# Two-layer trunk with S5, gated LRU and memory cross-attention

A Trainium2 kernel in Tile, and a series of changes to it. Each change is traced through the code, then its result is given.

The kernel builds one long list of weight steps and walks it in `run`: each pass runs the hooks of index `i`, then the callbacks due at `self.step`, then `mm_step(i)` on the PE, and it prepares weights for later steps. Operands are split into a high and a low F32R part, and each product in `mm_step` is three matmuls accumulated in PSUM; evacuations, normalisation (`rstd`) and operand preparation are queued with `at` and `hook`. The S5 scan, the two attentions and the LRU setup are generators that `run_side` advances while the Vector and Scalar engines have time to spare. The large tiles `A` and `B` hold the operands; during S5 the `B` slot holds `X0`, whose last 4000 columns (`tail`) serve as scratch for several purposes. Accesses to one tile are ordered as the code issues them, and a tile's slot is handed on after its last access.

## The inputs

The reference program's inputs, by name, type and shape:

~~~text
x: float32 [1, 256, 4096]
mem: float32 [1, 256, 4096]
w_in: float32 [2, 4096, 8192]
w_kv: float32 [2, 4096, 2048]
w_out: float32 [2, 4096, 4096]
pre_norm: float32 [2, 4096]
post_norm: float32 [2, 4096]
mem_norm: float32 [2, 4096]
s5_lam_re: float32 [1, 192, 64]
s5_lam_im: float32 [1, 192, 64]
s5_log_step: float32 [1, 192]
s5_b_re: float32 [1, 192, 64, 16]
s5_b_im: float32 [1, 192, 64, 16]
s5_c_re: float32 [1, 192, 16, 64]
s5_c_im: float32 [1, 192, 16, 64]
s5_d: float32 [1, 3072]
s5_w_glu: float32 [1, 3072, 3072]
s5_b_glu: float32 [1, 3072]
lru_conv_w: float32 [1, 4, 3072]
lru_conv_b: float32 [1, 3072]
lru_w_a: float32 [1, 12, 256, 256]
lru_b_a: float32 [1, 12, 256]
lru_w_x: float32 [1, 12, 256, 256]
lru_b_x: float32 [1, 12, 256]
lru_lam: float32 [1, 3072]
~~~

## The kernel

This version passes the check below. Parts that the changes do not touch are left out, as marked.

~~~python
from collections import deque
from contextlib import ExitStack
import numpy as np
import concourse.bass as bass
import concourse.tile as tile
from concourse import mybir
from concourse._compat import with_exitstack
from concourse.masks import make_identity
F32 = mybir.dt.float32
F32R = mybir.dt.float32r
I32 = mybir.dt.int32
AF = mybir.ActivationFunctionType
ALU = mybir.AluOpType
PSUM = bass.MemoryType.PSUM
DRAM = bass.MemoryType.DRAM
D = 4096
T = 256
E = 3072
XA = 1024
EPS = 1e-6
KD = D // 128
KE = E // 128
KX = XA // 128
NT = 96
BT = 48
TH = T // 2
MAGIC = 12582912.0
SM = {}
_o = 0
for _n, _w in (("pre", 2 * KD), ("post", 2 * KD), ("memg", 2 * KD), ("d", KE), ("bglu", KE),
               ("cw", 4 * KE), ("cb", KE), ("ba", KE), ("bx", KE), ("lam", KE)):
    SM[_n] = (_o, _w)
    _o += _w
SM_W = _o
def size(ap):
    n = 1
    for s in ap.shape[1:]:
        n *= s
    return n
class Trunk:
    def __init__(self, ctx, tc, I, out):
        self.tc, self.nc, self.I, self.out = tc, tc.nc, I, out
        self.ctx = ctx
        self.pe_t = self.dve_t = self.act_t = 0.0
        self.pieces = deque()
        self.due = {}
        self.hooks = {}
        self.step = -6
        self.side = deque()
        self.steps = []
        self.done = set()
        self.fine = False
        self.late = 0
    def _dve(self, c):
        self.dve_t += c
    def tt(self, out, a, b, op):
        self._dve(1.04 * size(out) + 70)
        self.nc.vector.tensor_tensor(out=out, in0=a, in1=b, op=op)
    def add(self, out, a, b):
        self.tt(out, a, b, ALU.add)
    def sub(self, out, a, b):
        self.tt(out, a, b, ALU.subtract)
    def mul(self, out, a, b):
        self.tt(out, a, b, ALU.mult)
    def stt(self, out, a, s, b, op0, op1):
        self._dve(1.04 * size(out) + 130)
        self.nc.vector.scalar_tensor_tensor(out=out, in0=a, scalar=s, in1=b, op0=op0, op1=op1)
    def ts(self, out, a, s1, op0, s2=None, op1=None):
        self._dve(0.55 * size(out) + 70)
        if op1 is None:
            self.nc.vector.tensor_scalar(out=out, in0=a, scalar1=s1, scalar2=None, op0=op0)
        else:
            self.nc.vector.tensor_scalar(out=out, in0=a, scalar1=s1, scalar2=s2, op0=op0, op1=op1)
    def vcopy(self, out, a):
        self._dve(0.7 * size(out) + 70)
        self.nc.vector.tensor_copy(out=out, in_=a)
    def recip(self, out, a):
        self._dve(7 * size(out) + 70)
        self.nc.vector.reciprocal(out=out, in_=a)
    def act(self, out, a, f=AF.Identity, **kw):
        self.act_t += 0.86 * size(out) + 110
        self.nc.scalar.activation(out=out, in_=a, func=f, **kw)
    def acopy(self, out, a):
        self.act_t += 0.86 * size(out) + 110
        self.nc.scalar.copy(out=out, in_=a)
    def mm(self, out, lhsT, rhs, start, stop, cost):
        self.pe_t += cost
        self.nc.tensor.matmul(out, lhsT=lhsT, rhs=rhs, start=start, stop=stop)
    def dma(self, out, in_):
        out, in_ = (a.bitcast(F32) if a.dtype == F32R else a for a in (out, in_))
        self.nc.sync.dma_start(out=out, in_=in_)
    def fill(self):
        if self.pieces:
            self.pieces.popleft()()
    def at(self, k, fn):
        self.due.setdefault(max(k, self.step + self.late), deque()).append(fn)
    def hook(self, i, fn):
        self.hooks.setdefault(i, []).append(fn)
    def setup(self):
        tc, ctx = self.tc, self.ctx
        P = lambda name, bufs, **kw: ctx.enter_context(tc.tile_pool(name=name, bufs=bufs, **kw))
        self.cpool = P("const", 1)
        self.wraw = P("wraw", 3)
        self.whi = P("whi", 6)
        self.wlo = P("wlo", 6)
        self.big = P("big", 1)
        self.ev = P("ev", 3)
        self.stp = P("st", 2)
        self.ps_acc = P("psacc", 4, space=PSUM)
        self.ps_x = P("psx", 3, space=PSUM)
        self.ps_m = P("psm", 1, space=PSUM)
        self.pm = self.ps_m.tile([128, 2, T], F32, name="pm")
        self.dram = P("dram", 1, space=DRAM)
        dt = lambda n, s, d=F32: self.dram.tile(s, d, name=n, tag=n)
        self.uF = dt("uF", [KE, 128, T])
        self.uHL = dt("uHL", [2, E, T])
        self.gF = dt("gF", [KE, 128, T])
        self.gHL = dt("gHL", [2, KE, 128, T])
        self.sil = dt("sil", [KE, 128, T])
        self.hs = dt("hs", [KE, 128, T])
        self.og = dt("og", [KD, 128, T])
        self.h1 = dt("h1", [KD, 128, T])
        self.qd = [dt(f"qd{i}", [KX, 128, T]) for i in range(2)]
        self.sq = [dt(f"sqd{i}", [KX, 128, T]) for i in range(2)]
        self.kd = [dt(f"kd{i}", [KX, 128, T]) for i in range(2)]
        self.vd = [dt(f"vd{i}", [2, 128, XA]) for i in range(2)]
        c = self.cpool
        self.sm = c.tile([128, SM_W], F32, name="sm")
        self.ones = c.tile([128, 128], F32, name="ones")
        self.ident = c.tile([128, 128], F32, name="ident")
        self.n4sp = c.tile([128, KE], F32, name="n4sp")
        self.acc = c.tile([128, 2, T], F32, name="acc")
        self.rbx = c.tile([128, T], F32, name="rbx")
        self.rbm = c.tile([128, T], F32, name="rbm")
        self.colm = c.tile([128, 2], F32, name="colm")
        self.nc.vector.memset(self.ones, 1.0)
        make_identity(self.nc, self.ident)
    def small(self, name, i, n=1):
        o, w = SM[name]
        return self.sm[:, o + i:o + i + n]
    def acc_square(self, src, first):
        sq = self.stp.tile([128, 2, T], F32, name="sq", tag="sq", bufs=1)
# ... lines 143 to 147 left out
    def rstd(self, rb, col, when, then=None):
        nc = self.nc
        st = {}
        def s0():
            ps = self.pm[:, 0, :]
            st["ps"] = ps
            for n in range(2):
                for j in range(2):
                    self.mm(ps[:, n:n + 1], self.acc[:, j, n * 128:n * 128 + 128], self.ones[:, 0:1],
                            j == 0, j == 1, 100)
        def s1():
            v = self.stp.tile([128, 8], F32, name="nv", tag="nv", bufs=2)
            st["v"] = v
            self.ts(v[:, 0:2], st["ps"][:, 0:2], 1.0 / D, ALU.mult, EPS, ALU.add)
            self.act(v[:, 2:4], v[:, 0:2], AF.Sqrt)
            self.act_t += 2700
        def s2():
            v = st["v"]
            self.recip(v[:, 4:6], v[:, 2:4])
            self.mul(v[:, 6:8], v[:, 4:6], v[:, 4:6])
            self.mul(v[:, 6:8], v[:, 6:8], v[:, 0:2])
            self.ts(v[:, 6:8], v[:, 6:8], -0.5, ALU.mult, 1.5, ALU.add)
            self.mul(col, v[:, 4:6], v[:, 6:8])
            dg = self.ev.tile([128, T], F32, name="dg", tag="e1")
            st["dg"] = dg
            for n in range(2):
                self.ts(dg[:, n * 128:n * 128 + 128], self.ident, col[:, n:n + 1], ALU.mult)
        def s3():
            ps = self.pm[:, 0, :]
            st["ps2"] = ps
            for n in range(2):
                self.mm(ps[:, n * 128:n * 128 + 128], self.ones, st["dg"][:, n * 128:n * 128 + 128],
                        True, True, 220)
        def s4():
            self.vcopy(rb, st["ps2"])
            if then is not None:
                then()
        for i, f in enumerate((s0, s1, s2, s3, s4)):
            self.at(when + i, f)
    def prep(self, src, gain, layer, dst, ks, square=False, last=False, rb=None, col=None):
        st = self.stp.tile([128, 2, T], F32, name="st", tag="st")
# ... lines 189 to 199 left out
        return go
    def prep_phase(self, start, src, gain, layer, dst, square=False, rb=None, col=None, spacing=1):
        def load(c):
            if c >= KD // 2:
                return
            f = self.prep(src, gain, layer, dst(), (2 * c, 2 * c + 1), square, c == KD // 2 - 1, rb, col)
            def go():
                f()
                load(c + 2)
            self.hook(start + c * spacing, go)
        self.hook(start - 3, lambda: load(0))
        self.hook(start - 2, lambda: load(1))
    def add_phase(self, w, nm, ks, operand, evac, mc=4, kc=2, vproj=False, ready=lambda kg: True):
        nkg = len(ks) // kc
        for mg in range(nm // mc):
            grp = {}
            for kg in range(nkg):
                self.steps.append(dict(w=w, idx=mg * nkg + kg, mg=mg, kg=kg, nkg=nkg, grp=grp, mc=mc, kc=kc,
                                       ks=ks[kg * kc:kg * kc + kc], operand=operand, evac=evac, v=vproj,
                                       ready=(lambda mg=mg, kg=kg: mg > 0 or ready(kg))))
    def load_w(self, i):
        if not 0 <= i < len(self.steps):
            return
        s = self.steps[i]
        raw = self.wraw.tile([128, 1024], F32, name="raw", tag="raw")
        self.dma(raw, s["w"][s["idx"]])
        s["raw"] = raw
    def split_w(self, i):
        if not 0 <= i < len(self.steps):
            return
        s = self.steps[i]
        raw = s.pop("raw")
        s["hi"], s["lo"] = [], []
        for h in range(2):
            hi = self.whi.tile([128, 512], F32R, name="hi", tag="hi")
            lo = self.wlo.tile([128, 512], F32R, name="lo", tag="lo")
            s["hi"].append(hi)
            s["lo"].append(lo)
            self.acopy(hi, raw[:, h * 512:h * 512 + 512])
            np_ = 2 if self.fine else 1
            for j in range(np_):
                def piece(j=j, h=h, hi=hi, lo=lo, n=512 // np_):
                    c = slice(j * n, j * n + n)
                    r = slice(h * 512 + j * n, h * 512 + j * n + n)
                    self.sub(lo[:, c], raw[:, r], hi[:, c].bitcast(F32))
                self.pieces.append(piece)
    def mm_step(self, i):
        s = self.steps[i]
        if "custom" in s:
            s["custom"](s)
            return
        hi, lo = s["hi"], s["lo"]
        X = s["operand"]()
        grp, mc, kc = s["grp"], s["mc"], s["kc"]
        if s["kg"] == 0:
            if s["v"]:
                grp["acc"] = [self.ps_acc.tile([128, 512], F32, name="acc", tag="acc") for _ in range(2)]
            else:
                grp["acc"] = [self.ps_acc.tile([128, 2, T], F32, name="acc", tag="acc") for _ in range(mc // 2)]
        for kk, k in enumerate(s["ks"]):
            first = s["kg"] == 0 and kk == 0
            last = s["kg"] == s["nkg"] - 1 and kk == kc - 1
            xh, xl = X[:, 0, k, :], X[:, 1, k, :]
            if s["v"]:
                wh, wl = hi[kk], lo[kk]
                for n in range(2):
                    a = grp["acc"][n]
                    r = slice(n * 128, n * 128 + 128)
                    self.mm(a, xh[:, r], wh, first, False, 217)
                    self.mm(a, xl[:, r], wh, False, False, 217)
                    self.mm(a, xh[:, r], wl, False, last, 217)
            else:
                for m in range(mc):
                    a = grp["acc"][m // 2][:, m % 2, :]
                    h, c = (kk * mc + m) // 4, (kk * mc + m) % 4 * 128
                    wh, wl = hi[h][:, c:c + 128], lo[h][:, c:c + 128]
                    self.mm(a, wh, xh, first and m % 2 == 0, False, 109)
                    self.mm(a, wh, xl, False, False, 109)
                    self.mm(a, wl, xh, False, last and m % 2 == 1, 109)
        if s["kg"] == s["nkg"] - 1:
            acc = grp["acc"]
            if s["v"]:
                for n in range(2):
                    self.at(self.step + 1 + 2 * n, lambda n=n: s["evac"](s["mg"], n, acc[n]))
            else:
                for m in range(mc):
                    self.at(max(self.step + 1, 21) + m, lambda m=m: s["evac"](s["mg"] * mc + m, acc[m // 2][:, m % 2, :]))
        del s["hi"], s["lo"]
    def run_side(self):
        while self.side and self.dve_t < self.pe_t and self.act_t < self.pe_t:
            self.late = 1
            try:
                if next(self.side[0]) == "wait":
                    return
            except StopIteration:
                self.side.popleft()
            finally:
                self.late = 0
    def run(self):
        n = len(self.steps)
        i = -5
        while i < n or self.due or self.side:
            self.step += 1
            for f in self.hooks.pop(i, ()):
                f()
            q = self.due.pop(self.step, None)
            while q:
                q.popleft()()
                self.fill()
                if not q:
                    q = self.due.pop(self.step, None)
            if not 0 <= i < n or self.steps[i]["ready"]():
                if 0 <= i < n:
                    self.mm_step(i)
                self.split_w(i + 2)
                i += 1
                w = i + 4
            else:
                self.pe_t += 2616
                w = -1
            self.dve_t = max(self.dve_t, self.pe_t - 3000)
            self.act_t = max(self.act_t, self.pe_t - 3000)
            self.run_side()
            while self.pieces:
                self.fill()
            self.load_w(w)
    def e(self, tag, dt=F32):
        return self.ev.tile([128, T], dt, name=tag, tag=tag)
    def ev_u0(self, m, ps):
        u, uh, ul = self.e("e1"), self.e("e2", F32R), self.e("e3", F32R)
        self.mul(u, ps, self.rbx)
        self.acopy(uh, u)
        def b():
            self.sub(ul, u, uh.bitcast(F32))
        def c():
            self.dma(self.uF[m], u)
            self.dma(self.uHL[0, m * 128:m * 128 + 128], uh)
            self.dma(self.uHL[1, m * 128:m * 128 + 128], ul)
            self.done.add(("u", m))
        self.at(self.step + 1, b)
        self.at(self.step + 2, c)
    def ev_silu(self, dst):
        def f(m, ps):
            g, sg, o = self.e("e1"), self.e("e2"), self.e("e3")
            self.mul(g, ps, self.rbx)
            self.act(sg, g, AF.Sigmoid)
            self.at(self.step + 1, lambda: self.mul(o, g, sg))
            self.at(self.step + 2, lambda: self.dma(dst[m], o))
        return f
    def ev_row(self, dst, rb):
        def f(m, ps):
            o = self.e("e1")
            self.mul(o, ps, rb)
            self.at(self.step + 2, lambda: self.dma(dst[m], o))
        return f
    def ev_v(self, dst):
        def f(half, n, ps):
            o = self.stp.tile([128, 2, T], F32, name="sq", tag="sq", bufs=1).rearrange("p a b -> p (a b)")
            self.act(o, ps, AF.Identity, scale=self.colm[:, n:n + 1])
            self.dma(dst[n, :, half * 512:half * 512 + 512], o)
        return f
    def put_mixed(self, X, k, y):
        self.acopy(X[:, 0, k, :], y)
        self.at(self.step + 1, lambda: self.sub(X[:, 1, k, :], y, X[:, 0, k, :].bitcast(F32)))
    def ev_glu(self, m, ps):
        st = self.stp.tile([128, 2, T], F32, name="st", tag="st")
# ... lines 366 to 369 left out
        def b():
            self.mul(y, sg, st[:, 0, :])
            self.mul(y, y, st[:, 1, :])
            self.put_mixed(self.B, m, y)
# ... lines 374 to 391 left out
    def boundary_begin(self):
        self.bdctx = ExitStack()
        self.bd = self.bdctx.enter_context(self.tc.tile_pool(name="bd", bufs=3))
        self.bdl = {}
    def boundary_load(self, c):
        if c >= KD // 2:
            return
        o = self.bd.tile([128, 2, T], F32, name="bo", tag="bo", bufs=2)
        x = self.bd.tile([128, 2, T], F32, name="bx", tag="bx", bufs=2)
# ... lines 401 to 404 left out
    def boundary(self):
        self.B = self.big.tile([128, 2, KD, T], F32R, name="Bhn", tag="B")
        rb = self.rbx.unsqueeze(1).to_broadcast([128, 2, T])
        for c in range(KD // 2):
            r = {}
            def f0(c=c, r=r):
                o, x = self.bdl.pop(c)
                h = self.bd.tile([128, 2, T], F32, name="bh", tag="bh", bufs=3)
# ... lines 413 to 415 left out
                self.add(h, h, x)
                self.boundary_load(c + 2)
            def f1(c=c, r=r):
                for j in range(2):
                    k = 2 * c + j
                    self.act(self.B[:, 0, k, :], r["h"][:, j, :], AF.Identity, scale=self.small("pre", KD + k))
                r["sq"] = self.bd.tile([128, 2, T], F32, name="bs", tag="bs", bufs=1)
                self.act(r["sq"], r["h"], AF.Square)
            def f2(c=c, r=r):
                h = r["h"]
                for j in range(2):
                    k = 2 * c + j
                    self.stt(self.B[:, 1, k, :], h[:, j, :], self.small("pre", KD + k),
                             self.B[:, 0, k, :].bitcast(F32), ALU.mult, ALU.subtract)
                if c == 0:
                    self.vcopy(self.acc, r["sq"])
                else:
                    self.add(self.acc, self.acc, r["sq"])
                for j in range(2):
                    self.dma(self.h1[2 * c + j], h[:, j, :])
                if c == KD // 2 - 1:
                    self.rstd(self.rbx2, self.colm2, self.step + 1, then=self.set_rb)
            w = self.step + 1 + 2 * c
            self.at(w, f0)
            self.at(w + 1, f1)
            self.at(w + 2, f2)
    def set_rb(self):
        self.rbx = self.rbx2
        self.bdctx.close()
        self.lru_begin()
    def ev_g1(self, m, ps):
        st = self.stp.tile([128, 2, T], F32, name="st", tag="st")
        self.dma(st[:, 0, :], self.hs[m])
        g, sg = self.e("e1"), self.e("e2")
        self.mul(g, ps, self.rbx)
        self.act(sg, g, AF.Sigmoid)
        def b():
            self.mul(g, g, sg)
            self.mul(g, g, st[:, 0, :])
            self.put_mixed(self.A, m, g)
        self.at(self.step + 1, b)
    def ev_out1(self, m, ps):
        if m == 0:
            self.fin = self.big.tile([128, 2, KD, T], F32, name="Bfin", tag="B")
# ... lines 460 to 480 left out
    def poly(self, p, x, cs):
        self.ts(p, x, cs[0], ALU.mult, cs[1], ALU.add)
        for c in cs[2:]:
            self.mul(p, p, x)
            self.ts(p, p, c, ALU.add)
# ... lines 486 to 560 left out
    def s5(self):
        I, at = self.I, self.at
        es = ExitStack()
        sp = es.enter_context(self.tc.tile_pool(name="s5", bufs=2))
        X0 = self.big.tile([128, 16384], F32, name="Bs5", tag="B")
        XN = BT * 2 * (TH + 1)
        X = X0[:, 0:XN].rearrange("p (n c t) -> p n c t", n=BT, c=2)
        tail = lambda o, n: X0[:, XN + o:XN + o + n]
        cf = sp.tile([128, 7 * NT], F32, name="cf", bufs=1)
        ar, ai, nai, kr, nki, k2r, nk2i = (cf[:, i * NT:(i + 1) * NT] for i in range(7))
        A2 = sp.tile([128, NT, 2, 2], F32, name="A2", bufs=1)
# ... lines 572 to 576 left out
        self.dma(th, I["s5l"][:, 2, :])
        yield "wait"
        yield "wait"
        self.ts(lr, lr, -1e-4, ALU.min)
        yield from self.exp_gen(dt, th, tmp[0:4] + [ki])
# ... lines 582 to 621 left out
        d0s = [sp.tile([128, 128], F32, name=f"d0{i}", tag=f"d0{i}", bufs=1) for i in range(2)]
        for t in d0s:
            self.nc.gpsimd.memset(t, 0.0)
        yield
        st = {}
        def load_h(i):
            if i >= NT // 2 or ("h", i) in st:
                return
            braw = tail(2560 + 512 * (i % 2), 512)
            self.dma(braw, I["s5b"][i])
            stack = sp.tile([128, 2, T], F32R, name="stack", tag="stack")
            src = self.uHL[:, i * 64:i * 64 + 64, :].rearrange("s (j c) t -> s c j t", j=2)
            for s in range(4):
                self.dma(stack[32 * s:32 * s + 32], src[s % 2])
            st["h", i] = [braw, stack, None]
        def split_h(i):
            if i >= NT // 2 or ("h", i) not in st or st["h", i][2] is not None:
                return
            s = st["h", i]
            b = sp.tile([128, 512], F32R, name="bhl", tag="bhl")
            s[2] = b
            self.acopy(b, s[0])
            at(self.step + 1, lambda: self.sub(b[64:128], s[0][64:128], b[64:128].bitcast(F32)))
        def ptmp(n):
            o = 1536 + 512 * (n % 2)
            return (tail(o, 256).rearrange("p (c t) -> p c t", c=2),
                    tail(o + 256, 256).rearrange("p (c t) -> p c t", c=2))
        def x_mm(blk, n):
            i = blk * BT + n
            ps = self.ps_x.tile([128, 2, T], F32, name="psx", tag="x")
            s = st["h", i // 2]
            for c in range(2):
                o = (i % 2) * 256 + c * 128
                self.mm(ps[:, c, :], s[2][:, o:o + 128], s[1][:, i % 2, :], True, True, 109)
            st["x", n] = ps.rearrange("p c (t e) -> p c e t", e=2)
            if i % 2 == 1:
                del st["h", i // 2]
        def x_act(blk, n):
            i = blk * BT + n
            ps = st["x", n]
            p1, p2 = ptmp(n)
            self.act(p1, ps[:, :, 0, :], AF.Identity, scale=ar[:, i:i + 1])
            self.act(p2[:, 0, :], ps[:, 1, 0, :], AF.Identity, scale=nai[:, i:i + 1])
            self.act(p2[:, 1, :], ps[:, 0, 0, :], AF.Identity, scale=ai[:, i:i + 1])
        def x_dve(blk, n):
            ps = st.pop(("x", n))
            p1, p2 = ptmp(n)
            xo = X[:, n, :, 1:]
            self.add(xo, ps[:, :, 1, :], p1)
            self.fill()
            self.add(xo, xo, p2)
        v4 = lambda t: t.rearrange("p (c j m) -> p c j m", c=2, j=4)
        def y_load(ct, part):
            s = st.setdefault(ct, {})
            if part == 0:
                s["craw"] = v4(tail(1536 + 256 * (ct % 2), 256))
                self.dma(s["craw"], I["s5c"][ct])
            elif part == 1:
                s["b2"] = v4(tail(2048 + 256 * (ct % 2), 256))
                self.dma(s["b2"], I["s5b2"][ct])
            else:
                s["u"] = sp.tile([128, T], F32, name="u", tag="u")
                self.dma(s["u"], self.uF[ct])
        def y_coef(ct):
            s = st[ct]
            P = v4(tail(3584, 256))
            Q = v4(sp.tile([128, 256], F32, name="cQ", tag="cQ", bufs=1))
            g = self.nc.gpsimd
            for i, (re, im) in enumerate(((kr, nki), (k2r, nk2i))):
                C = v4(tail(2560 + 512 * (ct % 2) + 256 * i, 256))
                b = lambda v: v[:, 4 * ct:4 * ct + 4].unsqueeze(1).unsqueeze(3).to_broadcast([128, 2, 4, 32])
                g.tensor_tensor(out=P, in0=s["craw"], in1=b(re), op=ALU.mult)
                g.tensor_tensor(out=Q, in0=s["craw"], in1=b(im), op=ALU.mult)
                g.tensor_tensor(out=C[:, 0], in0=P[:, 0], in1=Q[:, 1], op=ALU.add)
                g.tensor_tensor(out=C[:, 1], in0=Q[:, 0], in1=P[:, 1], op=ALU.subtract)
                s["C", i] = C
        def d0_mm(ct):
            s = st[ct]
            d = self.pm[:, 0, 0:32]
            for k in range(2):
                for j in range(4):
                    self.mm(d[32 * j:32 * j + 32], s["b2"][:, k, j, :], s["C", 0][:, k, j, :], k == 0, k == 1, 66)
        def d0_copy(ct):
            d = d0s[ct % 2]
            for j in range(4):
                r = slice(32 * j, 32 * j + 32)
                self.acopy(d[r, r], self.pm[r, 0, 0:32])
        def y_mm(blk, ct):
            s = st[ct]
            c = ct - blk * (BT // 4)
            ps = self.pm[:, 1, :].rearrange("p (e t) -> p e t", e=2)
            s["y"] = ps
            self.done.add(("ym", ct))
            ue = s["u"].rearrange("p (t e) -> p e t", e=2)[:, 0, :]
            self.mm(ps[:, 0, :], d0s[ct % 2], ue, True, False, 218)
            for e in range(2):
                for k in range(2):
                    for j in range(4):
                        self.mm(ps[32 * j:32 * j + 32, e, :], s["C", 1 - e][:, k, j, :],
                                X[:, c * 4 + j, k, e:e + TH], e == 1 and k == 0, k == 1, 74)
        def y_tasks(blk, ct, S):
            s = st.setdefault(ct, {})
            y = tail(256 * (ct % 4), 256)
            w = tail(1024 + 256 * (ct % 2), 256)
            r = {}
            def f3():
                v = lambda t: t.rearrange("p (t e) -> p e t", e=2)
                self.stt(v(y), v(s["u"]), self.small("d", ct), s["y"], ALU.mult, ALU.add)
            def f4():
                self.act(w, y, AF.Square)
                self.act(w, w, AF.Identity, scale=0.044715, bias=self.ones[:, 0:1])
            def f8():
                r["h"] = sp.tile([128, T], F32R, name="gh", tag="gh", bufs=1)
                self.acopy(r["h"], y)
            def f9():
                gl = sp.tile([128, T], F32R, name="gl", tag="gl", bufs=1)
                self.sub(gl, y, r["h"].bitcast(F32))
                self.dma(self.gF[ct], y)
                self.dma(self.gHL[0, ct], r["h"])
                self.dma(self.gHL[1, ct], gl)
                self.done.add(("g", ct))
                del st[ct]
            at(S - 5, lambda: y_load(ct, 0))
            at(S - 4, lambda: y_load(ct, 1))
            at(S - 2, lambda: y_coef(ct))
            at(S, lambda: y_load(ct, 2))
            at(S, lambda: d0_mm(ct))
            at(S + 1, lambda: d0_copy(ct))
            at(S + 2, lambda: y_mm(blk, ct))
            at(S + 3, f3)
            at(S + 4, f4)
            at(S + 5, lambda: self.mul(w, w, y))
            at(S + 6, lambda: self.act(w, w, AF.Sigmoid, scale=1.5957691216057308))
            at(S + 7, lambda: self.mul(y, y, w))
            at(S + 8, f8)
            at(S + 9, f9)
        for blk in range(NT // BT):
            for n in range(BT + 2):
                i = blk * BT + n
                if n < BT:
                    while ("u", min(blk * (BT // 4) + BT // 4 - 1, (i + 4) // 4)) not in self.done:
                        yield "wait"
                    if ("h", i // 2) not in st:
                        load_h(i // 2)
                        load_h(i // 2 + 1)
                        for _ in range(4):
                            yield "wait"
                    if st["h", i // 2][2] is None:
                        split_h(i // 2)
                        yield "wait"
                        yield "wait"
                if n >= 2:
                    x_dve(blk, n - 2)
                if 1 <= n <= BT:
                    x_act(blk, n - 1)
                if n < BT:
                    x_mm(blk, n)
                    if n % 2 == 1 and n < BT - 4:
                        load_h(i // 2 + 2)
                    if n % 2 == 0 and n < BT - 2:
                        split_h(i // 2 + 1)
                if n % 3 != 2:
                    yield "wait"
                else:
                    yield
            self.done.add(("seq", blk))
            self.fine = True
            c0 = blk * (BT // 4)
            for t in range(1, TH):
                m = sp.tile([128, BT, 2, 2], F32, name="m", tag="m")
                sb = X[:, :, :, t:t + 1].to_broadcast([128, BT, 2, 2])
                self.mul(m, A2[:, blk * BT:blk * BT + BT], sb)
                self.seqfill()
                xt = X[:, :, :, t + 1]
                self.add(xt, xt, m[:, :, 0, :])
                self.seqfill()
                self.add(xt, xt, m[:, :, 1, :])
                self.seqfill()
                yield
            self.fine = False
            self.done.add(("y", blk))
            S = self.step + 6
            for c in range(BT // 4):
                y_tasks(blk, c0 + c, S + 5 * c // 2)
            while ("ym", c0 + BT // 4 - 1) not in self.done:
                yield "wait"
        while ("g", KE - 1) not in self.done:
            yield "wait"
        es.close()
    def seqfill(self):
        if self.pieces:
            self.fill()
        else:
            self._dve(130)
    def attention(self, layer, X):
        es = ExitStack()
        ap = es.enter_context(self.tc.tile_pool(name=f"att{layer}", bufs=2))
        L = {}
        def load(h):
            if h >= 4:
                return
            q = ap.tile([128, 2, T], F32, name="q", tag="q")
            k = ap.tile([128, 2, T], F32, name="k", tag="k")
            v = ap.tile([128, 2, T], F32, name="v", tag="v")
            s = ap.tile([128, 2, T], F32, name="s", tag="s")
            for j in range(2):
                self.dma(q[:, j], self.qd[layer][2 * h + j])
                self.dma(k[:, j], self.kd[layer][2 * h + j])
                self.dma(s[:, j], self.sq[layer][2 * h + j])
                self.dma(v[:, j], self.vd[layer][j, :, h * 256:h * 256 + 256])
            L[h] = (q, k, v, s)
        load(0)
        for _ in range(3):
            yield "wait"
        for h in range(4):
            load(h + 1)
            q, k, v, s = L.pop(h)
            ps = self.ps_x.tile([128, 2, T], F32, name="pss", tag="x")
            for l in range(2):
                for j in range(2):
                    self.mm(ps[:, l, :], q[:, j, l * 128:l * 128 + 128], k[:, j, :], j == 0, j == 1, 432)
            yield "wait"
            p = ap.tile([128, 2, T], F32, name="p", tag="p", bufs=1)
            sc = ap.tile([128, 8], F32, name="sc", tag="sc")
# ... lines 846 to 853 left out
            self.act_t += 2700
            yield "wait"
            self.recip(sc[:, 6:8], sc[:, 4:6])
            for l in range(2):
                self.ts(p[:, l, :], p[:, l, :], sc[:, 6 + l:7 + l], ALU.mult)
            yield "wait"
            yield "wait"
            pT = ap.tile([128, 2, T], F32, name="pT", tag="pT", bufs=1)
            pst = self.ps_x.tile([128, 2, T], F32, name="pst", tag="x")
            for n in range(2):
                for l in range(2):
                    self.pe_t += 214
                    self.nc.tensor.transpose(pst[:, n, l * 128:l * 128 + 128], p[:, l, n * 128:n * 128 + 128],
                                             self.ident)
            yield "wait"
            self.acopy(pT, pst)
            yield "wait"
            yield "wait"
            pso = self.ps_x.tile([128, 2, T], F32, name="pso", tag="x")
            for d in range(2):
                for n in range(2):
                    self.mm(pso[:, d, :], v[:, n, d * 128:d * 128 + 128], pT[:, n, :], n == 0, n == 1, 432)
            yield "wait"
            self.mul(s, s, pso)
            o = X()[:, :, KE + 2 * h:KE + 2 * h + 2, :]
            self.acopy(o[:, 0], s)
            yield "wait"
            self.sub(o[:, 1], s, o[:, 0].bitcast(F32))
            yield
        self.done.add(("att", layer))
        es.close()
    def lru_setup(self):
        lam = self.small("lam", 0, KE)
        lp = self.lp
        s = [lp.tile([128, KE], F32, name=f"ls{i}", tag=f"ls{i}", bufs=1) for i in range(6)]
        ki = lp.tile([128, KE], I32, name="lki", tag="lki", bufs=1)
# ... lines 890 to 907 left out
    def lru_begin(self):
        self.lpctx = ExitStack()
        self.lp = self.lpctx.enter_context(self.tc.tile_pool(name="lru", bufs=2))
        self.side.append(self.lru_setup())
    def lru_block(self, b, G):
        lp, at = self.lp, self.at
        L = self.lru[b] = {}
        cw = lambda t, m: self.small("cw", t * KE + m)
        def load():
            L["u"] = lp.tile([128, 2, T], F32, name="u", tag="u", bufs=1)
            for j in range(2):
                self.dma(L["u"][:, j], self.uF[2 * b + j])
        def c0():
            L["xc"] = lp.tile([128, 2, T], F32, name="xc", tag="xc")
            for j in range(2):
                m = 2 * b + j
                self.act(L["xc"][:, j], L["u"][:, j], AF.Identity, scale=cw(3, m), bias=self.small("cb", m))
        def c1(j):
            xc, u = L["xc"][:, j], L["u"][:, j]
            for s in (1, 2, 3):
                self.stt(xc[:, s:], u[:, :T - s], cw(3 - s, 2 * b + j), xc[:, s:], ALU.mult, ALU.add)
                self.fill()
        def c2():
            L["xhl"] = lp.tile([128, 2, 2, T], F32R, name="xhl", tag="xhl", bufs=1)
            self.acopy(L["xhl"][:, 0], L["xc"])
        def c3():
            self.sub(L["xhl"][:, 1], L["xc"], L["xhl"][:, 0].bitcast(F32))
        def g0(m):
            i = 2 * b + m
            if m == 0:
                L["r"] = lp.tile([128, 2, T], F32, name="r", tag="r", bufs=1)
                L["ig"] = lp.tile([128, 2, T], F32, name="ig", tag="ig", bufs=1)
# ... lines 940 to 943 left out
        def g1():
            L["q"] = lp.tile([128, 2, T], F32, name="q", tag="q", bufs=1)
            self.ts(L["q"], L["r"], -1.0, ALU.mult, 1.0, ALU.add)
            self.mul(L["xc"], L["ig"], L["xc"])
        def g2():
            self.act(L["ig"], L["r"], AF.Sqrt, scale=-1.0)
            self.act_t += 2700
            self.recip(L["q"][:, 0], L["q"][:, 0])
        def g3():
            self.recip(L["q"][:, 1], L["q"][:, 1])
        def g4():
            L["a"] = lp.tile([128, 2, T], F32, name="a", tag="a", bufs=1)
            self.stt(L["a"], L["r"], 1.0, L["q"], ALU.add, ALU.mult)
            self.fill()
            self.stt(L["ig"], L["q"], 2.0, L["ig"], ALU.mult, ALU.mult)
        def g5():
            self.nc.vector.memset(L["ig"][:, :, 0:1], 1.0)
            self.fill()
            self.mul(L["xc"], L["xc"], L["ig"])
        def g6():
            for m in range(2):
                self._dve(480)
                self.nc.vector.tensor_tensor_scan(out=L["r"][:, m], data0=L["a"][:, m], data1=L["xc"][:, m],
                                                  initial=0.0, op0=ALU.mult, op1=ALU.add)
        def g7():
            for m in range(2):
                self.dma(self.hs[2 * b + m], L["r"][:, m])
            del self.lru[b]
# ... lines 972 to 976 left out
    def gate_step(self, s):
        L = self.lru[s["idx"]]
        hi, lo = s["hi"], s["lo"]
        ps = [self.ps_x.tile([128, 2, T], F32, name="psg", tag="x") for _ in range(2)]
# ... lines 981 to 994 left out
    def build(self):
# ... lines 996 to 998 left out
        self.colm2 = c.tile([128, 2], F32, name="colm2")
        self.rbx2 = c.tile([128, T], F32, name="rbx2")
        self.dma(self.sm, I["small"])
        self.A = self.big.tile([128, 2, KD, T], F32R, name="A", tag="A")
        allk = list(range(KD))
        A, B = (lambda: self.A), (lambda: self.B)
# ... lines 1005 to 1015 left out
        mark["glu"] = len(self.steps)
        self.add_phase(I["w_glu"], KE, list(range(KE)), A, self.ev_glu,
                       ready=lambda kg: ("gload", 2 * kg + 1) in self.done)
        mark["out0"] = len(self.steps)
        self.add_phase(I["w_out0"], KD, list(range(KE, KD)) + list(range(KE)), B, self.ev_out0,
                       ready=lambda kg: ("att", 0) in self.done)
        mark["v1"] = len(self.steps)
        self.add_phase(I["w_v1"], KX, allk, A, self.ev_v(self.vd[1]), vproj=True)
        mark["u1"] = len(self.steps)
        self.add_phase(I["w_u1"], KE, allk, B, lambda m, ps: self.ev_row(self.uF, self.rbx)(m, ps))
        self.add_phase(I["w_gq1"], KX, allk, B, self.ev_silu(self.sq[1]))
        self.add_phase(I["w_q1"], KX, allk, B, lambda m, ps: self.ev_row(self.qd[1], self.rbx)(m, ps))
        mark["gate1"] = len(self.steps)
        self.add_phase(I["w_g1"], KE, allk, B, self.ev_g1)
        gates = [mark["u1"] + 32 + 12 * b for b in range(12)]
        for b in range(12):
            self.steps.insert(gates[b], dict(w=I["w_lru"], idx=b, custom=self.gate_step, ready=lambda: True))
            self.hook(gates[b] - 12, lambda b=b: self.lru_block(b, self.step + 12))
        mark["out1"] = len(self.steps)
        self.add_phase(I["w_out1"], KD, list(range(KE, KD)) + list(range(KE)), A, self.ev_out1,
                       ready=lambda kg: ("att", 1) in self.done)
        self.prep_phase(-2, I["x"], "pre", 0, A, True, self.rbx, self.colm2)
        def newA(tag):
            def f():
                self.A_next = self.big.tile([128, 2, KD, T], F32R, name="A" + tag, tag="A")
            return f
        self.prep_phase(mark["k0"] - 14, I["mem"], "memg", 0, A, True, self.rbm, self.colm)
        self.prep_phase(mark["k1"] - 14, I["mem"], "memg", 1, A)
        def load_g(k):
            if ("gload", k) in self.done:
                return
            self.done.add(("gload", k))
            for s in range(2):
                self.dma(self.A[:, s, k, :], self.gHL[s, k])
        def try_g(k):
            if ("gload", k) in self.done:
                return
            if ("g", k) in self.done:
                load_g(k)
            else:
                self.at(self.step + 1, lambda: try_g(k))
        for k in range(KE):
            self.hook(mark["glu"] - 16 + k // 2 + 2, lambda k=k: try_g(k))
        def start_B():
            self.B = self.big.tile([128, 2, KD, T], F32R, name="Bmix", tag="B")
        def att0():
            start_B()
            while ("v", 0) not in self.done:
                yield "wait"
            yield from self.attention(0, B)
        self.side.append(self.s5())
        self.side.append(att0())
        def mem1():
            self.prep_phase(mark["out0"] + 8, I["mem"], "memg", 1, A, spacing=2)
        self.hook(mark["out0"] + 4, mem1)
        self.hook(mark["k1"] + 8, lambda: self.done.add(("v", 0)))
        def att1_begin():
            self.lpctx.close()
            self.side.append(self.attention(1, A))
# ... lines 1075 to 1077 left out
@with_exitstack
def kernel_body(ctx: ExitStack, tc: tile.TileContext, I: dict, out: bass.AP):
    with tc.manual_schedule():
        Trunk(ctx, tc, I, out).build()
def lay(w, mc=4, kc=2):
    K, M = w.shape
    a = w.reshape(K // 128 // kc, kc, 128, M // 128 // mc, mc, 128).transpose(3, 0, 2, 1, 4, 5)
    return np.ascontiguousarray(a).reshape(-1, 128, kc * mc * 128)
def cols(v):
    return np.ascontiguousarray(v.reshape(-1, 128).T)
def layout(i):
    A = {k: np.asarray(v) for k, v in i.items()}
# ... lines 1090 to 1130 left out
def build_nc(arrays):
    import concourse.bacc as _bacc
    nc = _bacc.Bacc("TRN2", target_bir_lowering=False, num_devices=1)
    I = {}
    for name, a in arrays.items():
        I[name] = nc.dram_tensor(f"in_{name}", a.shape, mybir.dt.from_np(a.dtype), kind="ExternalInput").ap()
    out = nc.dram_tensor("out_0", (KD, 128, T), F32, kind="ExternalOutput").ap()
# ... lines 1138 to 1140 left out
def kernel(**inputs):
    from concourse.bass_utils import run_bass_kernel_spmd as _run
    arrays = layout(inputs)
    nc = build_nc(arrays)
    r = _run(nc, [{f"in_{k}": v for k, v in arrays.items()}], core_ids=[0])
    o = np.asarray(r.results[0]["out_0"])
    return np.ascontiguousarray(o.reshape(D, T).T).reshape(1, T, D)
~~~

## The check

Each version is built for the chip and then run in the instruction-level simulator with its race detector on. The run must end, and the outputs must be finite and agree with the reference within bounds. A version can fail by a data race (a PSUM bank conflict among them), a semaphore race, a deadlock, NaN or inf, wrong values, a read of memory that it has not written, or a refusal by the build. The simulator fills memory that was never written with NaN and refuses most reads of bytes that still belong to an earlier tile. Tile gives a tile its slot at its first write; tiles of one tag take their slots in the order in which the code first writes them, while other ready work may be reordered; a deadlock over slots is found when the kernel is built.

## Change 1, to the kernel above

~~~diff
--- before.py
+++ after.py
@@ -45,7 +45,7 @@
         self.pieces = deque()
         self.due = {}
         self.hooks = {}
-        self.step = -6
+        self.step = -3
         self.side = deque()
         self.steps = []
         self.done = set()
@@ -95,7 +95,7 @@
     def at(self, k, fn):
         self.due.setdefault(max(k, self.step + self.late), deque()).append(fn)
     def hook(self, i, fn):
-        self.hooks.setdefault(i, []).append(fn)
+        self.hooks.setdefault(max(i, -2), []).append(fn)
     def setup(self):
         tc, ctx = self.tc, self.ctx
         P = lambda name, bufs, **kw: ctx.enter_context(tc.tile_pool(name=name, bufs=bufs, **kw))
@@ -218,14 +218,14 @@
                                        ks=ks[kg * kc:kg * kc + kc], operand=operand, evac=evac, v=vproj,
                                        ready=(lambda mg=mg, kg=kg: mg > 0 or ready(kg))))
     def load_w(self, i):
-        if not 0 <= i < len(self.steps):
+        if i >= len(self.steps):
             return
         s = self.steps[i]
         raw = self.wraw.tile([128, 1024], F32, name="raw", tag="raw")
         self.dma(raw, s["w"][s["idx"]])
         s["raw"] = raw
     def split_w(self, i):
-        if not 0 <= i < len(self.steps):
+        if i >= len(self.steps):
             return
         s = self.steps[i]
         raw = s.pop("raw")
@@ -283,7 +283,7 @@
                     self.at(self.step + 1 + 2 * n, lambda n=n: s["evac"](s["mg"], n, acc[n]))
             else:
                 for m in range(mc):
-                    self.at(max(self.step + 1, 21) + m, lambda m=m: s["evac"](s["mg"] * mc + m, acc[m // 2][:, m % 2, :]))
+                    self.at(max(self.step + 1, 20) + m, lambda m=m: s["evac"](s["mg"] * mc + m, acc[m // 2][:, m % 2, :]))
         del s["hi"], s["lo"]
     def run_side(self):
         while self.side and self.dve_t < self.pe_t and self.act_t < self.pe_t:
@@ -297,7 +297,9 @@
                 self.late = 0
     def run(self):
         n = len(self.steps)
-        i = -5
+        for i in range(3):
+            self.load_w(i)
+        i = -2
         while i < n or self.due or self.side:
             self.step += 1
             for f in self.hooks.pop(i, ()):
@@ -309,20 +311,19 @@
                 if not q:
                     q = self.due.pop(self.step, None)
             if not 0 <= i < n or self.steps[i]["ready"]():
+                if i >= 0:
+                    self.load_w(i + 3)
                 if 0 <= i < n:
                     self.mm_step(i)
                 self.split_w(i + 2)
                 i += 1
-                w = i + 4
             else:
                 self.pe_t += 2616
-                w = -1
             self.dve_t = max(self.dve_t, self.pe_t - 3000)
             self.act_t = max(self.act_t, self.pe_t - 3000)
             self.run_side()
             while self.pieces:
                 self.fill()
-            self.load_w(w)
     def e(self, tag, dt=F32):
         return self.ev.tile([128, T], dt, name=tag, tag=tag)
     def ev_u0(self, m, ps):
@@ -435,7 +436,7 @@
                     self.dma(self.h1[2 * c + j], h[:, j, :])
                 if c == KD // 2 - 1:
                     self.rstd(self.rbx2, self.colm2, self.step + 1, then=self.set_rb)
-            w = self.step + 1 + 2 * c
+            w = self.step + 1 + (3 * c) // 2
             self.at(w, f0)
             self.at(w + 1, f1)
             self.at(w + 2, f2)
@@ -627,7 +628,7 @@
         def load_h(i):
             if i >= NT // 2 or ("h", i) in st:
                 return
-            braw = tail(2560 + 512 * (i % 2), 512)
+            braw = tail(512 * (i % 2), 512)
             self.dma(braw, I["s5b"][i])
             stack = sp.tile([128, 2, T], F32R, name="stack", tag="stack")
             src = self.uHL[:, i * 64:i * 64 + 64, :].rearrange("s (j c) t -> s c j t", j=2)
@@ -643,7 +644,7 @@
             self.acopy(b, s[0])
             at(self.step + 1, lambda: self.sub(b[64:128], s[0][64:128], b[64:128].bitcast(F32)))
         def ptmp(n):
-            o = 1536 + 512 * (n % 2)
+            o = 1024 + 512 * (n % 2)
             return (tail(o, 256).rearrange("p (c t) -> p c t", c=2),
                     tail(o + 256, 256).rearrange("p (c t) -> p c t", c=2))
         def x_mm(blk, n):
@@ -711,7 +712,6 @@
             c = ct - blk * (BT // 4)
             ps = self.pm[:, 1, :].rearrange("p (e t) -> p e t", e=2)
             s["y"] = ps
-            self.done.add(("ym", ct))
             ue = s["u"].rearrange("p (t e) -> p e t", e=2)[:, 0, :]
             self.mm(ps[:, 0, :], d0s[ct % 2], ue, True, False, 218)
             for e in range(2):
@@ -780,11 +780,7 @@
                         load_h(i // 2 + 2)
                     if n % 2 == 0 and n < BT - 2:
                         split_h(i // 2 + 1)
-                if n % 3 != 2:
-                    yield "wait"
-                else:
-                    yield
-            self.done.add(("seq", blk))
+                yield "wait"
             self.fine = True
             c0 = blk * (BT // 4)
             for t in range(1, TH):
@@ -799,14 +795,11 @@
                 self.seqfill()
                 yield
             self.fine = False
-            self.done.add(("y", blk))
             S = self.step + 6
             for c in range(BT // 4):
                 y_tasks(blk, c0 + c, S + 5 * c // 2)
-            while ("ym", c0 + BT // 4 - 1) not in self.done:
+            while ("g", c0 + BT // 4 - 1) not in self.done:
                 yield "wait"
-        while ("g", KE - 1) not in self.done:
-            yield "wait"
         es.close()
     def seqfill(self):
         if self.pieces:
~~~

The change starts the schedule at step -3 with three preloaded weight tiles, clamps hooks to -2, lowers the evacuation floor to 20, moves `braw` and `ptmp`, respaces `boundary`, and makes each block of `s5` wait on `"g"`. Two things are to be checked: whether every callback `prep_phase` registers from start -2 still gets run, and whether `rbx` is written before the first `ev_u0` reads it.

`run` now begins at `i = -2`. `prep_phase(-2, ...)` registers `load(0)` under -5 and `load(1)` under -4, and `max(i, -2)` puts both under -2. The first pass executes `self.hooks.pop(i, ())`, which removes that list, and walks it. During the walk `load(0)` calls `self.hook(start + c * spacing, go)` with start -2 and c 0, which makes a fresh list under -2. `i` moves on to -1 and never returns, so this `go` is never called. `go` is also what calls `load(c + 2)`, so chunks 2, 4, up to 14 are lost with it. Only `load(1)`, whose `go` sits under -1, continues its chain.

Chunk 0 is k = 0 and 1 of `self.A`. `mm_step(0)` takes `xh, xl = X[:, 0, k, :], X[:, 1, k, :]` from k = 0.

For `rbx`, the odd chain still reaches c = 15 under key 13, and evacuations are floored at step 20. The matmuls of step 0 come 20 steps before that and read columns of `A` that nothing has written; a chip would contract stale bytes there.

Verdict: it reads memory that it has not written, or goes out of bounds.

Result: the version read memory that it had not written, or went out of bounds.

~~~text
RuntimeError: Attempt to read data for sbuf tensor A_122 (id: 16) accessed memory that's uninitialized
~~~

## Change 2, to the kernel above

This one passes the check and is taken as given; a later change starts from it.

~~~diff
--- before.py
+++ after.py
@@ -803,10 +803,8 @@
             S = self.step + 6
             for c in range(BT // 4):
                 y_tasks(blk, c0 + c, S + 5 * c // 2)
-            while ("ym", c0 + BT // 4 - 1) not in self.done:
+            while ("g", c0 + BT // 4 - 1) not in self.done:
                 yield "wait"
-        while ("g", KE - 1) not in self.done:
-            yield "wait"
         es.close()
     def seqfill(self):
         if self.pieces:
@@ -1034,7 +1032,7 @@
         mark["out1"] = len(self.steps)
         self.add_phase(I["w_out1"], KD, list(range(KE, KD)) + list(range(KE)), A, self.ev_out1,
                        ready=lambda kg: ("att", 1) in self.done)
-        self.prep_phase(-2, I["x"], "pre", 0, A, True, self.rbx, self.colm2)
+        self.prep_phase(0, I["x"], "pre", 0, A, True, self.rbx, self.colm2)
         def newA(tag):
             def f():
                 self.A_next = self.big.tile([128, 2, KD, T], F32R, name="A" + tag, tag="A")
~~~

## Change 3, on top of change 2

~~~diff
--- before.py
+++ after.py
@@ -45,7 +45,7 @@
         self.pieces = deque()
         self.due = {}
         self.hooks = {}
-        self.step = -6
+        self.step = -3
         self.side = deque()
         self.steps = []
         self.done = set()
@@ -95,7 +95,7 @@
     def at(self, k, fn):
         self.due.setdefault(max(k, self.step + self.late), deque()).append(fn)
     def hook(self, i, fn):
-        self.hooks.setdefault(i, []).append(fn)
+        self.hooks.setdefault(max(i, -2), []).append(fn)
     def setup(self):
         tc, ctx = self.tc, self.ctx
         P = lambda name, bufs, **kw: ctx.enter_context(tc.tile_pool(name=name, bufs=bufs, **kw))
@@ -218,14 +218,14 @@
                                        ks=ks[kg * kc:kg * kc + kc], operand=operand, evac=evac, v=vproj,
                                        ready=(lambda mg=mg, kg=kg: mg > 0 or ready(kg))))
     def load_w(self, i):
-        if not 0 <= i < len(self.steps):
+        if i >= len(self.steps):
             return
         s = self.steps[i]
         raw = self.wraw.tile([128, 1024], F32, name="raw", tag="raw")
         self.dma(raw, s["w"][s["idx"]])
         s["raw"] = raw
     def split_w(self, i):
-        if not 0 <= i < len(self.steps):
+        if i >= len(self.steps):
             return
         s = self.steps[i]
         raw = s.pop("raw")
@@ -283,7 +283,7 @@
                     self.at(self.step + 1 + 2 * n, lambda n=n: s["evac"](s["mg"], n, acc[n]))
             else:
                 for m in range(mc):
-                    self.at(max(self.step + 1, 21) + m, lambda m=m: s["evac"](s["mg"] * mc + m, acc[m // 2][:, m % 2, :]))
+                    self.at(max(self.step + 1, 23) + m, lambda m=m: s["evac"](s["mg"] * mc + m, acc[m // 2][:, m % 2, :]))
         del s["hi"], s["lo"]
     def run_side(self):
         while self.side and self.dve_t < self.pe_t and self.act_t < self.pe_t:
@@ -297,7 +297,9 @@
                 self.late = 0
     def run(self):
         n = len(self.steps)
-        i = -5
+        for i in range(3):
+            self.load_w(i)
+        i = -2
         while i < n or self.due or self.side:
             self.step += 1
             for f in self.hooks.pop(i, ()):
@@ -309,20 +311,19 @@
                 if not q:
                     q = self.due.pop(self.step, None)
             if not 0 <= i < n or self.steps[i]["ready"]():
+                if i >= 0:
+                    self.load_w(i + 3)
                 if 0 <= i < n:
                     self.mm_step(i)
                 self.split_w(i + 2)
                 i += 1
-                w = i + 4
             else:
                 self.pe_t += 2616
-                w = -1
             self.dve_t = max(self.dve_t, self.pe_t - 3000)
             self.act_t = max(self.act_t, self.pe_t - 3000)
             self.run_side()
             while self.pieces:
                 self.fill()
-            self.load_w(w)
     def e(self, tag, dt=F32):
         return self.ev.tile([128, T], dt, name=tag, tag=tag)
     def ev_u0(self, m, ps):
@@ -435,7 +436,7 @@
                     self.dma(self.h1[2 * c + j], h[:, j, :])
                 if c == KD // 2 - 1:
                     self.rstd(self.rbx2, self.colm2, self.step + 1, then=self.set_rb)
-            w = self.step + 1 + 2 * c
+            w = self.step + 1 + (3 * c) // 2
             self.at(w, f0)
             self.at(w + 1, f1)
             self.at(w + 2, f2)
@@ -627,7 +628,7 @@
         def load_h(i):
             if i >= NT // 2 or ("h", i) in st:
                 return
-            braw = tail(2560 + 512 * (i % 2), 512)
+            braw = tail(512 * (i % 2), 512)
             self.dma(braw, I["s5b"][i])
             stack = sp.tile([128, 2, T], F32R, name="stack", tag="stack")
             src = self.uHL[:, i * 64:i * 64 + 64, :].rearrange("s (j c) t -> s c j t", j=2)
@@ -643,7 +644,7 @@
             self.acopy(b, s[0])
             at(self.step + 1, lambda: self.sub(b[64:128], s[0][64:128], b[64:128].bitcast(F32)))
         def ptmp(n):
-            o = 1536 + 512 * (n % 2)
+            o = 1024 + 512 * (n % 2)
             return (tail(o, 256).rearrange("p (c t) -> p c t", c=2),
                     tail(o + 256, 256).rearrange("p (c t) -> p c t", c=2))
         def x_mm(blk, n):
@@ -711,7 +712,6 @@
             c = ct - blk * (BT // 4)
             ps = self.pm[:, 1, :].rearrange("p (e t) -> p e t", e=2)
             s["y"] = ps
-            self.done.add(("ym", ct))
             ue = s["u"].rearrange("p (t e) -> p e t", e=2)[:, 0, :]
             self.mm(ps[:, 0, :], d0s[ct % 2], ue, True, False, 218)
             for e in range(2):
@@ -780,11 +780,7 @@
                         load_h(i // 2 + 2)
                     if n % 2 == 0 and n < BT - 2:
                         split_h(i // 2 + 1)
-                if n % 3 != 2:
-                    yield "wait"
-                else:
-                    yield
-            self.done.add(("seq", blk))
+                yield "wait"
             self.fine = True
             c0 = blk * (BT // 4)
             for t in range(1, TH):
@@ -799,7 +795,6 @@
                 self.seqfill()
                 yield
             self.fine = False
-            self.done.add(("y", blk))
             S = self.step + 6
             for c in range(BT // 4):
                 y_tasks(blk, c0 + c, S + 5 * c // 2)
~~~

The change starts the schedule at step -3 with three preloaded weight tiles, clamps hooks to -2, raises the evacuation floor to 23, tightens `boundary`, and moves `braw` and `ptmp` within `X0`. Two things are to be checked: whether every hook clamped to -2 is registered before that key is popped, and whether the regions of `tail` shared by `braw`, `ptmp` and the y tasks are never live together.

Before `run`, `prep_phase(0, ...)` registers `load(0)` under -3 and `load(1)` under -2; the clamp puts both under -2. The first pass has `i = -2` and pops them. They hook `go` under 0 and 1, and each `go` hooks a key two further on, so no key is met after its pop. Weights keep pace: raw 0 to 2 are preloaded, and `load_w(i + 3)` stands one pass ahead of the `split_w` that needs it. Raw 3 takes the slot of raw 0, whose pieces drained in pass -2.

The tail has 16384 - 12384 = 4000 columns. `braw` uses 0 to 1023, shared with `y`; `ptmp` uses 1024 to 2047, shared with `w` and `craw`. In a block the last `x_dve` is at n = 49, and 127 scan turns precede `y_tasks`, whose first load is at `S - 5`. The next block's `load_h` stands behind the wait on `("g", 11)`, added in `f9` after the last read of `y`; prefetch stops at pair 23.

In `boundary`, `f2` of chunk c is queued before `f1` of c + 1, so one `bs` slot serves. The evacuation floor rises from 21 to 23 while the first `prep_phase` still starts at 0, so `rbx` gains two steps of margin.

Verdict: it passes the check.

Result: the version passed the check.

## Change 4, on top of change 3

~~~diff
--- before.py
+++ after.py
@@ -283,7 +283,7 @@
                     self.at(self.step + 1 + 2 * n, lambda n=n: s["evac"](s["mg"], n, acc[n]))
             else:
                 for m in range(mc):
-                    self.at(max(self.step + 1, 23) + m, lambda m=m: s["evac"](s["mg"] * mc + m, acc[m // 2][:, m % 2, :]))
+                    self.at(max(self.step + 1, 20) + m, lambda m=m: s["evac"](s["mg"] * mc + m, acc[m // 2][:, m % 2, :]))
         del s["hi"], s["lo"]
     def run_side(self):
         while self.side and self.dve_t < self.pe_t and self.act_t < self.pe_t:
@@ -420,7 +420,7 @@
                 for j in range(2):
                     k = 2 * c + j
                     self.act(self.B[:, 0, k, :], r["h"][:, j, :], AF.Identity, scale=self.small("pre", KD + k))
-                r["sq"] = self.bd.tile([128, 2, T], F32, name="bs", tag="bs", bufs=1)
+                r["sq"] = self.stp.tile([128, 2, T], F32, name="sq", tag="sq", bufs=1)
                 self.act(r["sq"], r["h"], AF.Square)
             def f2(c=c, r=r):
                 h = r["h"]
@@ -672,17 +672,14 @@
             self.fill()
             self.add(xo, xo, p2)
         v4 = lambda t: t.rearrange("p (c j m) -> p c j m", c=2, j=4)
-        def y_load(ct, part):
-            s = st.setdefault(ct, {})
-            if part == 0:
-                s["craw"] = v4(tail(1536 + 256 * (ct % 2), 256))
-                self.dma(s["craw"], I["s5c"][ct])
-            elif part == 1:
-                s["b2"] = v4(tail(2048 + 256 * (ct % 2), 256))
-                self.dma(s["b2"], I["s5b2"][ct])
-            else:
-                s["u"] = sp.tile([128, T], F32, name="u", tag="u")
-                self.dma(s["u"], self.uF[ct])
+        def y_load(ct):
+            craw = v4(tail(1536 + 256 * (ct % 2), 256))
+            self.dma(craw, I["s5c"][ct])
+            b2 = v4(tail(2048 + 256 * (ct % 2), 256))
+            self.dma(b2, I["s5b2"][ct])
+            u = sp.tile([128, T], F32, name="u", tag="u")
+            self.dma(u, self.uF[ct])
+            st[ct] = dict(craw=craw, b2=b2, u=u)
         def y_coef(ct):
             s = st[ct]
             P = v4(tail(3584, 256))
@@ -720,7 +717,7 @@
                         self.mm(ps[32 * j:32 * j + 32, e, :], s["C", 1 - e][:, k, j, :],
                                 X[:, c * 4 + j, k, e:e + TH], e == 1 and k == 0, k == 1, 74)
         def y_tasks(blk, ct, S):
-            s = st.setdefault(ct, {})
+            s = st[ct]
             y = tail(256 * (ct % 4), 256)
             w = tail(1024 + 256 * (ct % 2), 256)
             r = {}
@@ -741,10 +738,7 @@
                 self.dma(self.gHL[1, ct], gl)
                 self.done.add(("g", ct))
                 del st[ct]
-            at(S - 5, lambda: y_load(ct, 0))
-            at(S - 4, lambda: y_load(ct, 1))
-            at(S - 2, lambda: y_coef(ct))
-            at(S, lambda: y_load(ct, 2))
+            at(S - 4, lambda: y_coef(ct))
             at(S, lambda: d0_mm(ct))
             at(S + 1, lambda: d0_copy(ct))
             at(S + 2, lambda: y_mm(blk, ct))
@@ -794,10 +788,17 @@
                 self.add(xt, xt, m[:, :, 1, :])
                 self.seqfill()
                 yield
+                if t in (100, 104):
+                    y_load(c0 + (t - 100) // 4)
             self.fine = False
             S = self.step + 6
             for c in range(BT // 4):
-                y_tasks(blk, c0 + c, S + 5 * c // 2)
+                ct = c0 + c
+                if c >= 2:
+                    while self.step < S + 2 * c - 5:
+                        yield "wait"
+                    y_load(ct)
+                y_tasks(blk, ct, S + 2 * c)
             while ("g", c0 + BT // 4 - 1) not in self.done:
                 yield "wait"
         es.close()
@@ -1027,7 +1028,7 @@
         mark["out1"] = len(self.steps)
         self.add_phase(I["w_out1"], KD, list(range(KE, KD)) + list(range(KE)), A, self.ev_out1,
                        ready=lambda kg: ("att", 1) in self.done)
-        self.prep_phase(0, I["x"], "pre", 0, A, True, self.rbx, self.colm2)
+        self.prep_phase(-2, I["x"], "pre", 0, A, True, self.rbx, self.colm2)
         def newA(tag):
             def f():
                 self.A_next = self.big.tile([128, 2, KD, T], F32R, name="A" + tag, tag="A")
~~~

The change lowers the evacuation floor to 20, starts the first `prep_phase` at -2, moves the boundary's `sq` into `stp`, and issues `y_load` whole with y tasks two steps apart. Two things are to be checked: whether each `go` that `prep_phase` hooks is registered before its key is popped, and whether `b2`, `C` and `u` of one `ct` are fully read before `ct + 2` overwrites them.

`prep_phase(-2, ...)` puts `load(0)` and `load(1)` under the clamped key -2. `run` pops that list and walks it; `load(0)` then hooks its `go` under -2 again, a key not popped a second time. The even chunks of `self.A` are therefore never prepared. That fault shows only when the program executes, and the build must finish first.

Tag `u` of pool `s5` has two slots. `y_load` at t = 100 and t = 104 fills both. After the scan `S = self.step + 6`; for c = 2 the loop waits until the step reaches S + 4 - 5 = S - 1, and `y_load` then writes a third `u`. The first `u` is still to be read by `y_mm` at S + 2 and `f3` at S + 3, the second at S + 4 and S + 5. Under `tc.manual_schedule()` each engine keeps the order of the code: later weight loads stand behind this DMA on the sync queue, and the pieces that need those weights stand ahead of `f3` on the Vector engine. The DMA waits for a slot, the slot waits for `f3`, and `f3` waits behind the DMA: a deadlock.

The same early load replaces `b2` before `d0_mm` at S, and `y_coef(ct + 2)` rewrites `C` two steps before `y_mm(ct)`; those wrong values also need a run.

Verdict: it deadlocks.

Result: the version deadlocked.

~~~text
DeadlockException: Deadlock detected!
Tile u_7671 (needed by I-7672, InstDMACopy from kernel.py::91) is waiting for a slot of tag 'u' (without tag= or offset=, a tile's tag is its name) of pool 's5' (bufs=2); all of that tag's slots are held by u_6693, u_6841.
If the tiles on a line above must be live at the same time, raise bufs= for their tag or give some of them another tag.
  line 1138, in kernel: nc = build_nc(arrays)
  line 1132, in build_nc: with tile.TileContext(nc) as tc:
~~~

## Change 5, on top of change 3

~~~diff
--- before.py
+++ after.py
@@ -644,7 +644,7 @@
             self.acopy(b, s[0])
             at(self.step + 1, lambda: self.sub(b[64:128], s[0][64:128], b[64:128].bitcast(F32)))
         def ptmp(n):
-            o = 1024 + 512 * (n % 2)
+            o = 1536 + 512 * (n % 2)
             return (tail(o, 256).rearrange("p (c t) -> p c t", c=2),
                     tail(o + 256, 256).rearrange("p (c t) -> p c t", c=2))
         def x_mm(blk, n):
@@ -712,6 +712,7 @@
             c = ct - blk * (BT // 4)
             ps = self.pm[:, 1, :].rearrange("p (e t) -> p e t", e=2)
             s["y"] = ps
+            self.done.add(("ym", ct))
             ue = s["u"].rearrange("p (t e) -> p e t", e=2)[:, 0, :]
             self.mm(ps[:, 0, :], d0s[ct % 2], ue, True, False, 218)
             for e in range(2):
~~~

The change moves the `ptmp` scratch in `X0` from tail offset 1024 to 1536 and adds a `("ym", ct)` mark to `self.done` in `y_mm`. Two things are to be checked: whether the new `ptmp` range is free of live `craw`, `b2` and `braw` data whenever `x_act` writes it, and whether the added mark releases no wait early.

`ptmp` now covers columns 1536 to 2559 of the 4000 in the tail. `craw` has 1536 to 2047 and `b2` has 2048 to 2559; `braw` lies at 0 to 1023 and is not touched. `x_act` writes `ptmp` inside the 50-turn loop, and its last reader is `x_dve(blk, 47)` at n = 49. Then come 127 scan turns, and only afterwards does `y_tasks` queue `y_load(ct, 0)` at `S - 5` and `y_load(ct, 1)` at `S - 4`. In the other direction `craw` is last read by `y_coef` at `S - 2` and `b2` by `d0_mm` at `S`. The second block's first `x_act` stands behind the wait on `("g", 11)`, which `f9` adds at `S + 9`. Within the loop the two halves alternate, and `x_dve(n)` is issued before `x_act(n + 2)` reuses its half. All of this is one tile, `X0`, so overlapping accesses follow issue order.

The printed tests of `self.done` ask for `"u"`, `"g"`, `"gload"`, `"v"` and `"att"`. The block's wait names `("g", c0 + BT // 4 - 1)`, and `("ym", ct)` is a different tuple, so adding it releases none of them.

Verdict: it passes the check.

Result: the version passed the check.

## Change 6, on top of change 3

~~~diff
--- before.py
+++ after.py
@@ -436,7 +436,7 @@
                     self.dma(self.h1[2 * c + j], h[:, j, :])
                 if c == KD // 2 - 1:
                     self.rstd(self.rbx2, self.colm2, self.step + 1, then=self.set_rb)
-            w = self.step + 1 + (3 * c) // 2
+            w = self.step + 1 + 2 * c
             self.at(w, f0)
             self.at(w + 1, f1)
             self.at(w + 2, f2)
@@ -628,7 +628,7 @@
         def load_h(i):
             if i >= NT // 2 or ("h", i) in st:
                 return
-            braw = tail(512 * (i % 2), 512)
+            braw = tail(2560 + 512 * (i % 2), 512)
             self.dma(braw, I["s5b"][i])
             stack = sp.tile([128, 2, T], F32R, name="stack", tag="stack")
             src = self.uHL[:, i * 64:i * 64 + 64, :].rearrange("s (j c) t -> s c j t", j=2)
~~~

The change spaces the `boundary` chunks two steps apart instead of one and a half and moves `braw` from tail offset 0 to 2560. Two things are to be checked: whether each chunk of `self.B` and `rbx2` is written before the `u1` phase reads it, and whether the tail range `braw` shares with `C` holds no live coefficients when `load_h` writes it.

With `w = self.step + 1 + 2 * c`, `f2` of chunk 15 runs 33 steps after `boundary` is called. `rstd` takes steps 34 to 38, and its `s4` calls `set_rb`. The `v1` phase has 2 × 16 = 32 steps, so `u1` reads chunk c at `mark["v1"] + 32 + c` and evacuates first at `mark["v1"] + 48`, looking up `self.rbx` then. The spacing is the line printed in the kernel above, and the call is not in the diff. `v1` and `u1` have the default `ready`, so index and step advance together there and every distance from `boundary` to `u1` is that kernel's. One `bs` slot serves, since `f1` of c + 1 follows `f2` of c by a step.

`braw` takes 2560 to 3583, the range of `C`. In a block the last `load_h` is pair 23 at n = 43, while `y_coef` first writes `C` after the 127 scan turns. `C` is last read by `y_mm` at S + 2, and the next block's `load_h` stands behind `("g", 11)`, added by `f9` at S + 9. `ptmp`, at 1024 to 2047, stays clear of it.

Verdict: it passes the check.

Result: the version passed the check.

## Change 7, on top of change 3

~~~diff
--- before.py
+++ after.py
@@ -420,7 +420,7 @@
                 for j in range(2):
                     k = 2 * c + j
                     self.act(self.B[:, 0, k, :], r["h"][:, j, :], AF.Identity, scale=self.small("pre", KD + k))
-                r["sq"] = self.bd.tile([128, 2, T], F32, name="bs", tag="bs", bufs=1)
+                r["sq"] = self.stp.tile([128, 2, T], F32, name="sq", tag="sq", bufs=1)
                 self.act(r["sq"], r["h"], AF.Square)
             def f2(c=c, r=r):
                 h = r["h"]
@@ -672,17 +672,14 @@
             self.fill()
             self.add(xo, xo, p2)
         v4 = lambda t: t.rearrange("p (c j m) -> p c j m", c=2, j=4)
-        def y_load(ct, part):
-            s = st.setdefault(ct, {})
-            if part == 0:
-                s["craw"] = v4(tail(1536 + 256 * (ct % 2), 256))
-                self.dma(s["craw"], I["s5c"][ct])
-            elif part == 1:
-                s["b2"] = v4(tail(2048 + 256 * (ct % 2), 256))
-                self.dma(s["b2"], I["s5b2"][ct])
-            else:
-                s["u"] = sp.tile([128, T], F32, name="u", tag="u")
-                self.dma(s["u"], self.uF[ct])
+        def y_load(ct):
+            craw = v4(tail(1536 + 256 * (ct % 2), 256))
+            self.dma(craw, I["s5c"][ct])
+            b2 = v4(tail(2048 + 256 * (ct % 2), 256))
+            self.dma(b2, I["s5b2"][ct])
+            u = sp.tile([128, T], F32, name="u", tag="u")
+            self.dma(u, self.uF[ct])
+            st[ct] = dict(craw=craw, b2=b2, u=u)
         def y_coef(ct):
             s = st[ct]
             P = v4(tail(3584, 256))
@@ -720,7 +717,7 @@
                         self.mm(ps[32 * j:32 * j + 32, e, :], s["C", 1 - e][:, k, j, :],
                                 X[:, c * 4 + j, k, e:e + TH], e == 1 and k == 0, k == 1, 74)
         def y_tasks(blk, ct, S):
-            s = st.setdefault(ct, {})
+            s = st[ct]
             y = tail(256 * (ct % 4), 256)
             w = tail(1024 + 256 * (ct % 2), 256)
             r = {}
@@ -741,10 +738,7 @@
                 self.dma(self.gHL[1, ct], gl)
                 self.done.add(("g", ct))
                 del st[ct]
-            at(S - 5, lambda: y_load(ct, 0))
-            at(S - 4, lambda: y_load(ct, 1))
-            at(S - 2, lambda: y_coef(ct))
-            at(S, lambda: y_load(ct, 2))
+            at(S - 4, lambda: y_coef(ct))
             at(S, lambda: d0_mm(ct))
             at(S + 1, lambda: d0_copy(ct))
             at(S + 2, lambda: y_mm(blk, ct))
@@ -794,10 +788,17 @@
                 self.add(xt, xt, m[:, :, 1, :])
                 self.seqfill()
                 yield
+                if t in (100, 104):
+                    y_load(c0 + (t - 100) // 4)
             self.fine = False
             S = self.step + 6
             for c in range(BT // 4):
-                y_tasks(blk, c0 + c, S + 5 * c // 2)
+                ct = c0 + c
+                if c >= 2:
+                    while self.step < S + 2 * c - 5:
+                        yield "wait"
+                    y_load(ct)
+                y_tasks(blk, ct, S + 2 * c)
             while ("g", c0 + BT // 4 - 1) not in self.done:
                 yield "wait"
         es.close()
@@ -1027,7 +1028,7 @@
         mark["out1"] = len(self.steps)
         self.add_phase(I["w_out1"], KD, list(range(KE, KD)) + list(range(KE)), A, self.ev_out1,
                        ready=lambda kg: ("att", 1) in self.done)
-        self.prep_phase(0, I["x"], "pre", 0, A, True, self.rbx, self.colm2)
+        self.prep_phase(-2, I["x"], "pre", 0, A, True, self.rbx, self.colm2)
         def newA(tag):
             def f():
                 self.A_next = self.big.tile([128, 2, KD, T], F32R, name="A" + tag, tag="A")
~~~

The change moves the boundary's `sq` tile into `stp`, merges the parts of `y_load`, spaces the y tasks two steps apart, and starts the first `prep_phase` at -2. Two things are to be checked: whether `b2`, `C` and `u` of one `ct` are fully read before those of `ct + 2` replace them, and whether every `go` hooked by `prep_phase` is registered before `run` pops its key.

`y_load` now writes `craw`, `b2` and `u` in one call. Tag `u` of pool `s5` has two slots, and the calls at t = 100 and t = 104 fill them for the block's first two `ct`. Task c is based at S + 2c with `S = self.step + 6`. For c = 2 the generator waits until the step is S - 1 and then issues the DMA into a third `u`. The readers of the first are `y_mm` at S + 2 and `f3` at S + 3; those of the second come at S + 4 and S + 5.

The kernel runs under `tc.manual_schedule()`, and the code issues that DMA ahead of all these readers. The third `u` needs a slot, a slot needs `f3` of the first `ct`, and `f3` stands four steps behind that DMA. Later weight loads stand behind that DMA on the sync queue, and the pieces that need those weights stand ahead of `f3` on the Vector engine, so with three tiles wanted on two slots the build cannot proceed. `b2` (replaced at S - 1, read by `d0_mm` at S) and `C` (rewritten at S + 2c, read by `y_mm` at S + 2c + 2) are overwritten early too, which only an execution would show.

`prep_phase(-2, ...)` adds another such fault: `load(0)` runs from the popped list of key -2 and hooks `go` under -2, so the even chunks of `self.A` stay unwritten. The build stops before that.

Verdict: it deadlocks.

Result: the version deadlocked.

~~~text
DeadlockException: Deadlock detected!
Tile u_7739 (needed by I-7740, InstDMACopy from kernel.py::91) is waiting for a slot of tag 'u' (without tag= or offset=, a tile's tag is its name) of pool 's5' (bufs=2); all of that tag's slots are held by u_6732, u_6918.
If the tiles on a line above must be live at the same time, raise bufs= for their tag or give some of them another tag.
  line 1138, in kernel: nc = build_nc(arrays)
  line 1132, in build_nc: with tile.TileContext(nc) as tc:
~~~
